# A change to a kernel

A Trainium2 kernel in raw Bass. Each change is traced through the code before it is run; then its result is given, and at the end why.

## The inputs

From the reference program:

~~~python
D_MODEL = 2048
BATCH = 1
SEQ = 256
DEPTH = 1
POOL_WINDOWS = (2, 4, 8, 16)
POOL_GROUPS = 4
POOL_GROUP_DIM = D_MODEL // 16
POOL_WIDTH = POOL_GROUPS * POOL_GROUP_DIM
GDN_HEAD_DIM = 128
GDN_HEADS = (3 * D_MODEL // 8) // GDN_HEAD_DIM
GDN_WIDTH = GDN_HEADS * GDN_HEAD_DIM
GDN_CONV = 4
GDN_CHUNK = 64
LRU_BLOCK_DIM = 128
LRU_WIDTH = D_MODEL - POOL_WIDTH - GDN_WIDTH
LRU_BLOCKS = LRU_WIDTH // LRU_BLOCK_DIM
LRU_CONV = 4
LRU_C = 8.0
IN_SIZES = (POOL_WIDTH, GDN_WIDTH, GDN_WIDTH, GDN_WIDTH, GDN_WIDTH, GDN_HEADS, GDN_HEADS, LRU_WIDTH, LRU_WIDTH)
IN_COLS = POOL_WIDTH + 4 * GDN_WIDTH + 2 * GDN_HEADS + 2 * LRU_WIDTH
D_FF = 3 * D_MODEL
FFN_CONV = 3
EPS = 1e-6
DEPTH_2 = 2
CHUNK = 64
Q_BLOCK = 128
N_BRANCH = 3
BRANCH_WIDTH = D_MODEL // 2
A_NOPE = 128
A_ROPE = 64
A_V = 128
A_HEADS = BRANCH_WIDTH // A_V
A_Q_RANK = D_MODEL // 4
A_KV_RANK = D_MODEL // 8
A_ROPE_THETA = 10000.0
B_DK = 64
B_DV = 128
B_HEADS = BRANCH_WIDTH // B_DV
B_ROT = B_DK // 4
def setup_inputs(seed=0):
    out = dict(first_inputs(seed))
    for name, value in second_inputs(seed + 1).items():
        if name != "x":
            out[name + "_2"] = value
    return out
def setup_inputs(seed=0):
    import zlib
    import numpy as np
    out = dict(_drawn_inputs(seed))
    spreads = {}
    factors = {'norm1_w': 3.225,
     'pool_b': 8.0,
     'gdn_norm_w': 5.776,
     'lru_conv_b': 2.809,
     'lru_ba': 8.0,
     'lru_bx': 8.0,
     'norm2_w': 3.378,
     'g_pre_2': 4.1,
     'a_g_cq_2': 8.0,
     'a_g_ckv_2': 8.0,
     'a_g_q_2': 8.0,
     'a_g_k_2': 8.0,
     'b_g_q_2': 8.0,
     'b_g_k_2': 8.0,
     'b_g_sub_2': 8.0,
     'c_g_q_2': 8.0,
     'c_g_k_2': 8.0,
     'c_rel_bias_2': 4.687}
    for name, (base, spread) in spreads.items():
        noise = np.random.default_rng([zlib.crc32(name.encode()), seed]).standard_normal(out[name].shape)
        drawn = base * np.exp(spread * noise) if base else spread * noise
        out[name] = jnp.asarray(drawn.astype(out[name].dtype))
    for name, factor in factors.items():
        out[name] = (out[name] * factor).astype(out[name].dtype)
    return out
~~~

## The kernel

This version passes the check below. Parts that the changes do not touch are left out, as marked.

~~~python
from contextlib import ExitStack
import concourse.bass as bass
import numpy as np
from concourse import mybir
F32 = mybir.dt.float32
F32R = mybir.dt.float32r
ALU = mybir.AluOpType
ACT = mybir.ActivationFunctionType
LN_EXP = "natural_log_exp_and_others"
GELU_TANH = "gelu_apprx_tanh_and_others"
SIGMOID = "sigmoid_and_others"
P = 128
SEQ = 256
# ... lines 14 to 23 left out
LB = 6
# ... lines 25 to 30 left out
NH = 8
# ... lines 32 to 62 left out
def first_constants():
# ... lines 64 to 67 left out
    for b in (1, 2, 4, 8, 16, 32):
        pair = t // (2 * b)
        low = ((pair[:, None] == pair[None, :]) & ((t // b)[:, None] % 2 == 1) & ((t // b)[None, :] % 2 == 0))
# ... lines 71 to 80 left out
def build_program(nc, t, out):
    with ExitStack() as ctx:
        S = Semaphores(nc)
# ... lines 84 to 86 left out
        def at_least(eng, name, value):
            if isinstance(value, int) and value <= 0:
                return
            eng.wait_ge(S[name], value)
# ... lines 91 to 99 left out
        eps = sb("eps", 1)
# ... lines 101 to 103 left out
        bank = [ctx.enter_context(nc.psum_tensor(f"bank{i}", [P, 512], F32)) for i in range(2)]
# ... lines 105 to 161 left out
        def gained_hi(act, ns, k, gain):
            act.activation(h[:, tile(k), 0:SEQ], x[:, tile(k), :], ACT.Copy, scale=gain).then_inc(S["h_hi"], 1)
# ... lines 164 to 169 left out
        def square_tile(act, j, k, b, gain=None):
            at_least(act, "tile_acc", (KT - 1) * j + k - 1)
            act.activation(sqx[:, b % 2, 0:SEQ].unsqueeze(1), x[:, bass.ds(k, 1), :], ACT.Square).then_inc(S["tile_sq"], 1)
            if gain is not None:
                act.activation(sqx[:, b % 2, SEQ:2 * SEQ].unsqueeze(1), x[:, bass.ds(k, 1), :], ACT.Square, scale=gain).then_inc(S["tile_sq2"], 1)
# ... lines 175 to 197 left out
        def factor_act(act, r, j, out):
            act.wait_ge(S["sum_mm"], j + 1)
            act.activation(out, m[0][:, 0:SEQ], ACT.Ln, bias=eps[:, 0:1], scale=1.0 / D).then_inc(S["norm_r"], 1)
            act.wait_ge(S["norm_r"], r + 1)
            act.activation(out, out, ACT.Exp, scale=-0.5).then_inc(S["norm_r"], 1)
# ... lines 203 to 207 left out
def first_block(nc, t, ctx, S, g):
    sb, at_least = g["sb"], g["at_least"]
    load_unit, split_hi, split_hi_part, split_lo, split_lo_part, unit, unit_tiles, of = (
        g[k] for k in ("load_unit", "split_hi", "split_hi_part", "split_lo", "split_lo_part", "unit", "unit_tiles", "of"))
    x, h, ident, ones, eps = (g[k] for k in ("x", "h", "ident", "ones", "eps"))
    bank, m, shared, mixed = g["bank"], g["m"], g["shared"], g["mixed"]
# ... lines 214 to 217 left out
    with ExitStack() as scope:
# ... lines 219 to 262 left out
        osq, ors = o_sr[:, 0, :], o_sr[:, 1, :]
# ... lines 264 to 278 left out
        pd, py = sig, pre
# ... lines 280 to 302 left out
        def _(pool):
            pool.memset(eps[:, :], EPS).then_inc(S["eps_set"], 1)
# ... lines 305 to 350 left out
        def _(act):
# ... lines 352 to 354 left out
            for c in range(4):
# ... lines 356 to 360 left out
                for e in (2 * c, 2 * c + 1):
                    at_least(act, "norm_add", e - 1)
                    act.activation(sqx[:, e % 2, :], x[:, 2 * e:2 * e + 2, :], ACT.Square).then_inc(S["norm_sq"], 1)
            def first_factor():
# ... lines 365 to 367 left out
                act.activation(rn[:, :], m[0][:, 0:SEQ], ACT.Ln, bias=eps[:, 0:1], scale=1.0 / D).then_inc(S["norm_r"], 1)
                act.wait_ge(S["norm_r"], 1)
                act.activation(rn[:, :], rn[:, :], ACT.Exp, scale=-0.5).then_inc(S["norm_r"], 1)
            def sigmoid(i, b):
                act.wait_ge(S["silu_1p"], 4 * i + b + 1)
                act.activation(sig[:, b, :], sig[:, b, :], ACT.Ln).then_inc(S["silu_ln"], 1)
                act.wait_ge(S["silu_ln"], 4 * i + b + 1)
                act.activation(sig[:, b, :], sig[:, b, :], ACT.Exp, scale=-1.0).then_inc(S["silu_r"], 1)
            def take(i, b):
                act.wait_ge(S["u_done"], 4 * i + b + 1)
                at_least(act, ("k_normed", "k_normed", "kv_tr")[b], i)
                act.activation(pre[:, b, :], sig[:, b, :], ACT.Copy,
                               scale=vec("gdn_conv", i * 12 + 4 * b + 3)).then_inc(S["tap0"], 1)
            def take_z(i):
                act.wait_ge(S["u_done"], 4 * i + 4)
                act.activation(sig[:, 3, :], pre[:, 3, :], ACT.Exp, scale=-1.0).then_inc(S["silu_e"], 1)
            def activate(i, b):
                act.wait_ge(S["conv"], 9 * i + 3 * b + 3)
                act.activation(sig[:, b, :], pre[:, b, :], ACT.Exp, scale=-1.0).then_inc(S["silu_e"], 1)
                sigmoid(i, b)
            def squares(i):
                act.wait_ge(S["silu"], 4 * i + 2)
                act.activation(sq[:, :, :], pre[:, 0:2, :], ACT.Square).then_inc(S["qk_sq"], 1)
# ... lines 391 to 424 left out
            def norm_factor(j):
                act.wait_ge(S["qk_ss"], j + 1)
                act.activation(rs[:, :, :], m[0][:, :].rearrange("p (k s) -> p k s", k=2), ACT.Ln,
                               bias=eps[:, 0:1]).then_inc(S["qk_ln"], 1)
                act.wait_ge(S["qk_ln"], j + 1)
                act.activation(rs[:, :, :], rs[:, :, :], ACT.Exp, scale=-0.5).then_inc(S["qk_rs"], 1)
            def decay_rows(j):
                act.wait_ge(S["grow"], j + 1)
                act.activation(expg[:, :], m[2][:, 0:SEQ], ACT.Exp).then_inc(S["expg"], 1)
            def mix(j, side, more=True):
                side("split")
                act.wait_ge(S["dec"], 2 * j + 2)
                act.activation(dec[:, :], dec[:, :], ACT.Exp).then_inc(S["edec"], 1)
                side(0)
                act.wait_ge(S["kv_tr"], j + 1)
                for k, (src, col) in enumerate(((0, egd), (0, bexpg), (2, beta))):
                    for p in range(2):
                        act.activation(kcols[:, 2 * k + p, :], m[1][:, (src + p) * P:(src + p + 1) * P], ACT.Copy,
                                       scale=col[:, p, bass.ds(j, 1)]).then_inc(S["kcols"], 1)
# ... lines 444 to 450 left out
                act.activation(osq[:, :], m[3][:, 0:SEQ], ACT.Square).then_inc(S["osq"], 1)
                act.wait_ge(S["oss"], j + 1)
                act.activation(ors[:, :], m[4][:, 0:SEQ], ACT.Ln, bias=eps[:, 0:1], scale=1.0 / P).then_inc(S["oln"], 1)
                act.wait_ge(S["oln"], j + 1)
                act.activation(ors[:, :], ors[:, :], ACT.Exp, scale=-0.5).then_inc(S["ors"], 1)
# ... lines 456 to 463 left out
            for b in range(3):
# ... lines 465 to 470 left out
                if b == 1:
                    split_hi(act, 0, 3)
                    act.wait_ge(S["sp_abs"], 1)
                    act.activation(sp_e[:, :], sp_t[:, :], ACT.Exp).then_inc(S["sp_e"], 1)
                    act.activation(beta[:, :, :], ab_sb[:, :, GH:2 * GH],
                                   ACT.Exp, scale=-1.0).then_inc(S["beta_e"], 1)
                    act.activation(na[:, :], vec("a_log"), ACT.Exp).then_inc(S["a_exp"], 1)
# ... lines 478 to 483 left out
            act.activation(bexpg[:, :, :], sums[:, 0:12].rearrange("p (k c) -> p k c", k=2), ACT.Exp).then_inc(S["exp_gc"], 1)
            act.wait_ge(S["gd"], 1)
            act.activation(egd[:, :, :], egd[:, :, :], ACT.Exp).then_inc(S["egd"], 1)
# ... lines 487 to 489 left out
            def gate_exponentials(i):
# ... lines 491 to 495 left out
                for s in range(2):
                    act.wait_ge(S["gate_mm"], 2 * i + s + 1)
                    for k in range(2):
                        act.activation(lg[i][:, s, k, :], m[s][:, k * SEQ:(k + 1) * SEQ], ACT.Exp, scale=-1.0,
                                       bias=neg_b[:, bass.ds(k * LB + 2 * i + s, 1)]).then_inc(S["lru_ge"], 1)
            def decays(i):
                act.wait_ge(S["lru_g1"], i + 1)
                act.activation(lg[i], lg[i], ACT.Ln).then_inc(S["lru_gln"], 1)
                act.wait_ge(S["lru_gln"], i + 1)
                act.activation(lg[i], lg[i], ACT.Exp, scale=-1.0).then_inc(S["lru_g"], 1)
# ... lines 506 to 508 left out
                for s in range(2):
                    act.activation(la[:, s, :], lg[i][:, s, 0, :], ACT.Exp,
                                   scale=decay_cols[:, 2 * i + s:2 * i + s + 1]).then_inc(S["lru_a"], 1)
            def roots(i):
                act.preload_act_table_set(GELU_TANH)
                at_least(act, "lru_bi", i)
                for s in range(2):
                    act.activation(lt[:, s, :], lg[i][:, s, 0, :], ACT.Tanh,
                                   scale=decay_cols[:, LB + 2 * i + s:LB + 2 * i + s + 1]).then_inc(S["lru_t"], 1)
# ... lines 518 to 524 left out
            def conv_tap(i, s):
# ... lines 526 to 528 left out
                act.activation(conv_of[i][:, s, :], lru_in[s], ACT.Identity, bias=vec("lru_cb", blk),
                               scale=vec("lru_conv", blk * 4 + 3)).then_inc(S["ltap0"], 1)
# ... lines 531 to 575 left out
            def ffn_third(third, last):
                n0 = B_FFN + third * FFN_BODIES
                with act.Fori(0, 8) as i:
                    n = n0 + i
                    for s in range(2):
                        pair = third * 16 + 2 * i + s
                        split_hi(act, n, 2 * s + 1)
                        act.wait_ge(S["ff_u"], pair + 1)
                        act.wait_ge(S[f"ff_prod{s}"], third * 8 + i)
                        act.activation(fg[:, s, :], pre[:, s, :], ACT.Copy,
                                       scale=vec("ffn_conv", 3 * pair + 2)).then_inc(S["ftap0"], 1)
                        act.wait_ge(S["fconv"], 2 * pair + 2)
# ... lines 588 to 609 left out
        def _(dve):
# ... lines 611 to 734 left out
            def mix(j, side, more=True):
# ... lines 736 to 796 left out
                dve.wait_ge(S["ors"], j + 1)
                at_least(dve, "mix_hi", j)
                dve.scalar_tensor_tensor(oy[:, :], m[3][:, 0:SEQ], vec("gdn_norm"), ors[:, :], ALU.mult,
# ... lines 800 to 982 left out
            def ffn_third(third, last):
                n0 = B_FFN + third * FFN_BODIES
                with dve.Fori(0, 8) as i:
                    n = n0 + i
                    for s in range(2):
                        pair = third * 16 + 2 * i + s
                        split_lo(dve, n, 2 * s + 1)
                        dve.wait_ge(S["unit_done"], 4 * n + 2 * s + 1)
                        dve.wait_ge(S["fconv"], 2 * pair)
                        scaled(dve, pre[:, s, :], bank[0]).then_inc(S["ff_u"], 1)
                        dve.wait_ge(S["ftap0"], pair + 1)
                        for d in (1, 2):
                            if d > 1:
                                dve.wait_ge(S["fconv"], 2 * pair + d - 1)
                            dve.scalar_tensor_tensor(fg[:, s, d:], pre[:, s, 0:SEQ - d], vec("ffn_conv", 3 * pair + 2 - d),
# ... lines 998 to 1005 left out
                        dve.wait_ge(S["ff_v"], pair + 1)
                        dve.wait_ge(S["ff_gelu"], pair + 1)
# ... lines 1008 to 1027 left out
        def _(pe):
# ... lines 1029 to 1047 left out
            def mix(j, fill):
# ... lines 1049 to 1130 left out
                pe.wait_ge(S["osq"], j + 1)
                pe.matmul(m[4][:, 0:SEQ], ones, osq[:, :], start=True, stop=True).then_inc(S["oss"], 1)
# ... lines 1133 to 1221 left out
            def ffn_third(third, last):
                n0 = B_FFN + third * FFN_BODIES
                with pe.Fori(0, 8) as i:
                    n = n0 + i
                    for s in range(2):
                        pair = third * 16 + 2 * i + s
                        at_least(pe, "ff_u", pair)
# ... lines 1229 to 1231 left out
                        pe.wait_ge(S["ff_v"], pair)
# ... lines 1233 to 1254 left out
L_PRE, L_A, L_B, L_C, L_OUT, L_BODIES = 0, 2, 6, 22, 46, 50
# ... lines 1256 to 1262 left out
BR_A, BR_B, BR_C = 0, 1, 2
# ... lines 1264 to 1284 left out
def hybrid_layers(nc, t, out, ctx, S, g):
    sb, at_least = g["sb"], g["at_least"]
    load_unit, split_hi, split_lo, split_lo_part, unit, unit_tiles, of = (
        g[k] for k in ("load_unit", "split_hi", "split_lo", "split_lo_part", "unit", "unit_tiles", "of"))
    x, h, ident, ones, ones64, eps, shared = (g[k] for k in ("x", "h", "ident", "ones", "ones64", "eps", "shared"))
    bank, m, sqx, tn, rn, mid = (g[k] for k in ("bank", "m", "sqx", "tn", "rn", "mixed"))
# ... lines 1291 to 1293 left out
    with ExitStack() as scope:
# ... lines 1295 to 1321 left out
        osq, ors = tn[:, 1, 0:SEQ], tn[:, 1, SEQ:2 * SEQ]
# ... lines 1323 to 1341 left out
        def head_no(l, br, hd):
            return l * 3 * NH + br * NH + hd
# ... lines 1344 to 1351 left out
        def walk(eng, l, pair_body, head_body, comb_body, latents, pair_hooks, pair_tail, head_hooks, head_tail, table):
# ... lines 1353 to 1355 left out
            def later_pair(i):
                def hooks(k):
                    pair_tail(l, i - 2, k)
                    pair_hooks(l, i - 1, k)
                return hooks
# ... lines 1361 to 1367 left out
            def later_head(br, i):
                def hooks(k):
                    head_hooks(l, br, i - 1, k)
                    head_tail(l, br, i - 2, k)
                return hooks
            def last_head(br, i):
                def hooks(k):
                    if k % 2 == 0:
                        step = 2 * (i % 2) + k // 2
                        if i < 2:
                            later_head(br, NH)(step)
                        else:
                            head_tail(l, br, NH - 1, step)
                return hooks
# ... lines 1382 to 1445 left out
        def _(pool):
# ... lines 1447 to 1456 left out
            for l in range(NL):
# ... lines 1458 to 1481 left out
                def head_squares(br, i):
                    at = 2 * (n0 + (L_B, L_C)[br - BR_B] + i - N_FIRST) + 1
                    low_squares(head_no(l, br, i), split_no(l, br, i), 0, at)
                def head_gate(br, i):
                    gated(head_no(l, br, i), 0, head_no(l, br, i))
                with pool.Fori(0, NH // 2) as i:
                    for e in range(2):
                        T = head_no(l, BR_A, 2 * i + e)
# ... lines 1490 to 1495 left out
                def band_bias(i):
                    pool.wait_ge(S["max0"], 2 * head_no(l, BR_C, i))
                    pool.dma_start(bias_t[:, :], t["bias"][l * NH + i, :, :]).then_inc(S["bias_in"], 16)
# ... lines 1499 to 1510 left out
        def _(act):
            act.preload_act_table_set(LN_EXP)
            def final_factor():
                factor_act(act, 4, 1, r1)
                act.wait_ge(S["final_ms"], 2)
                act.activation(rn[:, :], rn[:, :], ACT.Ln, bias=eps[:, 0:1]).then_inc(S["norm_r"], 1)
                act.wait_ge(S["norm_r"], 7)
                act.activation(rn[:, :], rn[:, :], ACT.Exp, scale=-0.5).then_inc(S["norm_r"], 1)
            def z_take(n, b, e):
                act.wait_ge(S[f"bank{b % 2}"], 2 * (n - N_FIRST) + b // 2 + 1)
                act.activation(sig[:, e, :], pre[:, 7 + e, :], ACT.Exp, scale=-1.0).then_inc(S["z_e"], 1)
            def z_sigmoid(T, e):
                act.wait_ge(S["z_1p"], T + 1)
                act.activation(sig[:, e, :], sig[:, e, :], ACT.Ln).then_inc(S["z_ln"], 1)
                act.wait_ge(S["z_ln"], T + 1)
                act.activation(sig[:, e, :], sig[:, e, :], ACT.Exp, scale=-1.0).then_inc(S["z_sig"], 1)
            def squares(T, k, src, dst):
                act.wait_ge(S["h_ss"], T)
                act.activation(dst[:, k, :], src, ACT.Square).then_inc(S["h_sq"], 1)
            def norm(br, T, B=None):
                act.wait_ge(S["h_ss"], T + 1)
                act.wait_ge(S["qk_n"], 2 * T)
                if br == BR_B:
                    act.wait_ge(S["b_rope"], 3 * B)
                act.activation(rs, m[0][:, :].rearrange("p (k s) -> p k s", k=2), ACT.Ln, bias=eps[:, 0:1],
                               scale=1.0 / (64 if br == BR_B else P)).then_inc(S["h_ln"], 1)
                act.wait_ge(S["h_ln"], T + 1)
                act.activation(rs, rs, ACT.Exp, scale=-0.5).then_inc(S["h_rs"], 1)
            def v_copy(T, V, src, dst):
                act.wait_ge(S["v_tr"], V + 1)
                act.wait_ge(S["o_mm"], T)
                act.activation(dst, src, ACT.Copy).then_inc(S["v_tok"], 1)
            def exponentials(br, T, B):
                for c in range(2 if br == BR_B else 1):
                    act.wait_ge(S[f"neg_max{c}"], (B if c else T) + 1)
                    for k, (a, b) in enumerate(((0, P), (P, 3 * P))):
                        act.activation(sc[:, c, a:b], sc[:, c, a:b], ACT.Exp, bias=stat[:, 0, 2 * c + k:2 * c + k + 1],
                                       accum_out=stat[:, 1, 2 * c + k:2 * c + k + 1]).then_inc(S[f"prob{c}"], 1)
            def p_copy(T):
                act.wait_ge(S["p_tr"], T + 1)
                act.wait_ge(S["o_mm"], T)
                act.activation(p_t[:, :], m[5][:, 0:3 * P], ACT.Copy).then_inc(S["p_t"], 1)
            def out_squares(T, B):
                act.wait_ge(S["o_mm"], T + 1)
                act.wait_ge(S["b_ss"], B)
                act.activation(osq, m[2][:, 0:SEQ], ACT.Square).then_inc(S["b_sq"], 1)
            def out_norm(B):
                act.wait_ge(S["b_ss"], B + 1)
                act.wait_ge(S["b_on"], B)
                act.activation(ors, m[1][:, 0:SEQ], ACT.Ln, bias=eps[:, 0:1], scale=1.0 / P).then_inc(S["b_ln"], 1)
                act.wait_ge(S["b_ln"], B + 1)
                act.activation(ors, ors, ACT.Exp, scale=-0.5).then_inc(S["b_rs"], 1)
            def out_hi(T, slot):
                act.wait_ge(S["o_gated"], T + 1)
                act.activation(mid[:, slot, 0:SEQ], oy[:, :].unsqueeze(1), ACT.Copy).then_inc(S["hi_out"], 1)
            def pair_hooks(l, j, k):
                T, pair = head_no(l, BR_A, 2 * j), l * (NH // 2) + j
                if k == 0:
                    norm(BR_A, T)
                    for b in range(2):
                        act.wait_ge(S[f"bank{b}"], 2 * (base(l) - N_FIRST) + 2 * (L_A + j) + 2)
                    squares(T + 1, 0, pre[:, 1, :], sq)
                    squares(T + 1, 1, pre[:, 4, :], sq)
                elif k == 1:
                    norm(BR_A, T + 1)
                    v_copy(T, v_no(l, BR_A, j), m[4][:, :].rearrange("p (e s) -> p e s", e=2), v_tok[:, :, :])
                    exponentials(BR_A, T, None)
                elif k == 2:
                    p_copy(T)
                    exponentials(BR_A, T + 1, None)
                else:
                    p_copy(T + 1)
            def pair_tail(l, j, k):
                if k == 0:
                    out_hi(head_no(l, BR_A, 2 * j), place(BR_A, 2 * j))
                elif k == 1:
                    out_hi(head_no(l, BR_A, 2 * j + 1), place(BR_A, 2 * j + 1))
            def head_hooks(l, br, j, k):
                T, B = head_no(l, br, j), b_no(l, j)
                if k == 0:
                    norm(br, T, B)
                elif k == 1:
                    z_sigmoid(T, 0)
                elif k == 2:
                    v_copy(T, v_no(l, br, j), m[0][:, 0:SEQ], v_tok[:, 0, :])
                    exponentials(br, T, B)
            def head_tail(l, br, j, k):
                T, B = head_no(l, br, j), b_no(l, j)
                if k == 0:
                    p_copy(T)
                elif k == 1 and br == BR_B:
                    out_squares(T, B)
                elif k == 2 and br == BR_B:
                    out_norm(B)
                elif k == 3:
                    out_hi(T, place(br, j))
            def pair_body(l, i, hooks):
# ... lines 1608 to 1632 stand in the diff
                    z_sigmoid(T + b - 2, b - 2)
            def head_body(l, br, i, hooks):
                n, T = base(l) + (L_B, L_C)[br - 1] + i, head_no(l, br, i)
                for b in range(4):
                    split_hi(act, n + (b + 1) // 4, (b + 1) % 4)
                    hooks(b)
                    if b < 2:
                        act.wait_ge(S[f"bank{b}"], 2 * (n - N_FIRST) + 1)
                        squares(T, b, pre[:, 3 * b, :], sq_hi)
                    elif b == 3:
                        z_take(n, 3, 0)
            def gate_exponential(l, br, i, s):
                act.activation(sg[:, s, :], sg[:, s, :], ACT.Exp, scale=-1.0).then_inc(S["gate_e"], 1)
            def gate_sigmoid(l, br, i, s):
                at = shared_gate_no(l, br, i, s) + 1
                act.wait_ge(S["gate_1p"], at)
                act.activation(sg[:, s, :], sg[:, s, :], ACT.Ln).then_inc(S["gate_ln"], 1)
                act.wait_ge(S["gate_ln"], at)
                act.activation(sg[:, s, :], sg[:, s, :], ACT.Exp, scale=-1.0).then_inc(S["gate_sig"], 1)
            def comb_body(l, br, i, hooks, split_y=False):
                n = base(l) + L_COMB[br] + i
                for b in range(4):
                    split_hi(act, n + (b + 1) // 4, (b + 1) % 4, (HALF, UNIT)[b % 2])
                    hooks(b)
                    if b % 2 == 0:
                        continue
                    act.wait_ge(S["bank0"], 2 * (n - N_FIRST) + b // 2 + 1)
                    if shares_unit(br, i):
                        gate_exponential(l, br, i, b // 2)
                        gate_sigmoid(l, br, i, b // 2)
                    else:
                        act.activation(sg[:, b // 2, :], sg[:, b // 2, :], ACT.Sigmoid).then_inc(S["gate_sig"], 1)
                if split_y:
                    act.wait_ge(S["y_done"], l * 2 * KT + KT + 2 * i + 2)
                    act.activation(mid[:, bass.ds(2 * i + 8, 2), 0:SEQ], y[:, bass.ds(2 * i, 2), :], ACT.Copy).then_inc(S["y_hi"], 1)
            for l in range(NL):
                n0 = base(l)
                act.preload_act_table_set(LN_EXP)
                def latent_square(b):
                    if b < 6:
                        act.wait_ge(S[f"bank{b % 2}"], 2 * l * L_BODIES + b // 2 + 1)
                    else:
                        act.wait_ge(S["kr_raw"], l + 1)
                    act.activation(y[:, 8 + b, :], y[:, b, :], ACT.Square).then_inc(S["lat_sq"], 1)
                def latent_factor(part):
                    src, width = ((m[0][:, 0:SEQ], 4 * P), (m[0][:, SEQ:2 * SEQ], 2 * P), (m[1][:, 0:SEQ], 64))[part]
                    act.wait_ge(S["lat_ss"], 3 * l + part + 1)
                    act.activation(lat_rs[:, part, :], src, ACT.Ln, bias=eps[:, 0:1], scale=1.0 / width).then_inc(S["lat_ln"], 1)
                    act.wait_ge(S["lat_ln"], 3 * l + part + 1)
                    act.activation(lat_rs[:, part, :], lat_rs[:, part, :], ACT.Exp, scale=-0.5).then_inc(S["lat_rs"], 1)
                def latent_hi(part):
                    at, n = LATENT[part]
                    act.wait_ge(S["lat_n"], 7 * l + at + n)
                    act.activation(mid[:, LAT + at:LAT + at + n, 0:SEQ], y[:, 8 + at:8 + at + n, :], ACT.Copy).then_inc(S["lat_hi"], 1)
                for b in range(8):
                    cols = {5: HALF, 6: HALF}.get(b, UNIT)
                    split_hi(act, n0 + (b + 1) // 4, (b + 1) % 4, cols)
                    if 1 <= b <= 6:
                        latent_square(b - 1)
                    if b == 6:
                        latent_factor(0)
                    elif b == 7:
                        latent_hi(0)
                    if l == 0 and b == 0:
                        final_factor()
                    if b == 4:
                        act.wait_ge(S["lam_ss"], l + 1)
                        act.activation(lam[:, 2:4], m[1][:, 0:2], ACT.Exp).then_inc(S["lam_e"], 1)
                def latents(k):
                    if k == 0:
                        latent_square(6)
                        latent_factor(1)
                    elif k == 1:
                        latent_hi(1)
                        latent_factor(2)
                walk(act, l, pair_body, head_body, comb_body, latents, pair_hooks, pair_tail, head_hooks, head_tail,
                     act.preload_act_table_set)
                split_hi(act, n0 + L_OUT, 1)
                act.preload_act_table_set(LN_EXP)
                act.wait_ge(S["y_done"], (l + 1) * 2 * KT)
# ... lines 1713 to 1730 left out
        def _(dve):
            def final_factor():
                dve.wait_ge(S["norm_r"], 6)
                dve.scalar_tensor_tensor(rn[:, :], m[0][:, SEQ:2 * SEQ], 1.0 / D, r1, ALU.mult, ALU.mult).then_inc(S["final_ms"], 1)
                dve.wait_ge(S["final_ms"], 1)
                dve.tensor_tensor(rn[:, :], rn[:, :], r1, ALU.mult).then_inc(S["final_ms"], 1)
                dve.wait_ge(S["norm_r"], 8)
                dve.tensor_tensor(rn[:, :], rn[:, :], r1, ALU.mult).then_inc(S["norm_r"], 1)
            def z_one(T, e):
                dve.wait_ge(S["z_e"], T + 1)
                dve.tensor_scalar(sig[:, e, :], sig[:, e, :], 1e18, 1.0, ALU.min, ALU.add).then_inc(S["z_1p"], 1)
            def norm(l, br, T, B, e):
                dve.wait_ge(S["h_rs"], T + 1)
                dve.wait_ge(S["score0"], T)
                gk = vec(l, ("ak_n", "bk", "ck_h")[br])
                gi = (0, 2, 3)[br]
                q_dst, k_dst = (rope[:, 0, :], rope[:, 1, :]) if br == BR_B else (qk[:, 3, :], qk[:, 2, :])
                dve.scalar_tensor_tensor(q_dst, pre[:, e, :], gq[:, gi:gi + 1], rs[:, 0, :], ALU.mult, ALU.mult).then_inc(S["qk_n"], 1)
                dve.scalar_tensor_tensor(k_dst, pre[:, 3 + e, :], gk, rs[:, 1, :], ALU.mult, ALU.mult).then_inc(S["qk_n"], 1)
            def rotate(T, B):
                dve.wait_ge(S["score1"], B)
                dve.wait_ge(S["qk_n"], 2 * T + 2)
                dve.memset(stat[:, 3, 2:3], 0.0)
                dve.stream_shuffle(rs, rope, B_PARTNERS).then_inc(S["b_rot"], 1)
                dve.wait_ge(S["b_rot"], B + 1)
                dve.tensor_tensor(rs, rs, sin_b.unsqueeze(1).broadcast_to([P, 2, SEQ]), ALU.mult).then_inc(S["b_sin"], 1)
                dve.tensor_tensor(rope, rope, cos_b.unsqueeze(1).broadcast_to([P, 2, SEQ]), ALU.mult).then_inc(S["b_cos"], 1)
                dve.wait_ge(S["b_sin"], B + 1)
                dve.wait_ge(S["b_cos"], B + 1)
                for k, r in enumerate((slice(0, 64), slice(64, P))):
                    dve.tensor_tensor(qk[r, k, :], rope[r, 0, :], rs[r, 0, :], ALU.add).then_inc(S["b_rope"], 1)
                dve.tensor_tensor(qk[:, 2, :], rope[:, 1, :], rs[:, 1, :], ALU.add).then_inc(S["b_rope"], 1)
            def maxima(br, T, B):
                dve.wait_ge(S["p_tr"], T)
                for c in range(2 if br == BR_B else 1):
                    cnt = B if c else T
                    dve.wait_ge(S[f"score{c}"], cnt + 1)
                    if br == BR_C:
                        dve.wait_ge(S["bias_ok"], B + 1)
                    msk = bias_t if br == BR_C else mask
                    dve.memset(stat[:, 3, c:c + 1], 0.0)
                    for k, (a, b) in enumerate(((0, P), (P, 3 * P))):
                        ins = dve.tensor_tensor_reduce(sc[:, c, a:b], m[3 + c][:, a:b], msk[:, a:b], 1.0, -3.0e38, ALU.add,
                                                       ALU.max, stat[:, 2, 2 * c + k:2 * c + k + 1])
                        ins.then_inc(S[f"max{c}"], 1)
                    dve.wait_ge(S[f"max{c}"], 2 * cnt + 2)
                    dve.tensor_scalar(stat[:, 0, 2 * c:2 * c + 2], stat[:, 2, 2 * c:2 * c + 2], -1.0, None, ALU.mult).then_inc(S[f"neg_max{c}"], 1)
            def divide(br, T, B):
                dve.wait_ge(S["prob0"], 2 * T + 2)
                if br == BR_B:
                    dve.wait_ge(S["prob1"], 2 * B + 2)
                nstat = 4 if br == BR_B else 2
                dve.reciprocal(stat[:, 2, 0:nstat], stat[:, 1, 0:nstat]).then_inc(S["recip"], 1)
                dve.wait_ge(S["recip"], T + 1)
                if br == BR_B:
                    dve.tensor_scalar(stat[:, 2, 2:4], stat[:, 2, 2:4], lam[:, 4:5], None, ALU.mult).then_inc(S["b_lam"], 1)
                    dve.wait_ge(S["b_lam"], B + 1)
                for k, (a, b) in enumerate(((0, P), (P, 3 * P))):
                    dve.tensor_scalar(sc[:, 0, a:b], sc[:, 0, a:b], stat[:, 2, k:k + 1], None, ALU.mult).then_inc(S["p_norm"], 1)
                if br == BR_B:
                    dve.wait_ge(S["p_norm"], 2 * T + 2)
                    for k, (a, b) in enumerate(((0, P), (P, 3 * P))):
                        dve.scalar_tensor_tensor(sc[:, 0, a:b], sc[:, 1, a:b], stat[:, 2, 2 + k:3 + k], sc[:, 0, a:b],
                                                 ALU.mult, ALU.add).then_inc(S["b_diff"], 1)
            def gate_out(br, T, B, e):
                dve.wait_ge(S["o_mm"], T + 1)
                dve.wait_ge(S["lo_out"], T)
                dve.wait_ge(S["hi_out"], T)
                if br == BR_B:
                    dve.wait_ge(S["b_rs"], B + 1)
                    dve.scalar_tensor_tensor(oy[:, :], m[2][:, 0:SEQ], gq[:, 4:5], ors, ALU.mult, ALU.mult).then_inc(S["b_on"], 1)
                    dve.wait_ge(S["b_on"], B + 1)
                dve.wait_ge(S["z_silu"], T + 1)
                dve.tensor_tensor(oy[:, :], oy[:, :] if br == BR_B else m[2][:, 0:SEQ], zs[:, e, :], ALU.mult).then_inc(S["o_gated"], 1)
            def out_lo(T, slot):
                dve.wait_ge(S["hi_out"], T + 1)
                dve.wait_ge(S["o_gated"], T + 1)
                dve.tensor_tensor(mid[:, slot, SEQ:2 * SEQ], oy[:, :].unsqueeze(1), mid[:, slot, 0:SEQ].bitcast(F32),
                                  ALU.subtract).then_inc(S["lo_out"], 1)
            def pair_turn(pair):
                dve.wait_ge(S["qr_n"], pair + 1)
                dve.memset(stat[:, 3, 2:3], 0.0)
                dve.stream_shuffle(rope[:, 1, :], rope[:, 0, :], A_PARTNERS).then_inc(S["qr_rot"], 1)
# ... lines 1814 to 1821 stand in the diff
            def pair_hooks(l, j, k):
# ... lines 1823 to 1829 stand in the diff
                    divide(BR_A, T, None)
                elif k == 2:
                    maxima(BR_A, T + 1, None)
                    divide(BR_A, T + 1, None)
                else:
                    gate_out(BR_A, T, None, 0)
            def pair_tail(l, j, k):
                T = head_no(l, BR_A, 2 * j)
                if k == 0:
                    out_lo(T, place(BR_A, 2 * j))
                    gate_out(BR_A, T + 1, None, 1)
                elif k == 1:
                    out_lo(T + 1, place(BR_A, 2 * j + 1))
            def divides_at(br, j):
                last = isinstance(j, int) and j == NH - 1
                return 2 if br == BR_B and not last else 3
            def head_hooks(l, br, j, k):
                T, B = head_no(l, br, j), b_no(l, j)
                if k == 0:
                    norm(l, br, T, B, 0)
                    z_one(T, 0)
                    if br == BR_B:
                        rotate(T, B)
                elif k == 1:
                    return
                elif k == 2:
                    maxima(br, T, B)
                if k == divides_at(br, j):
                    divide(br, T, B)
            def head_tail(l, br, j, k):
                T, B = head_no(l, br, j), b_no(l, j)
                if k == 2:
                    gate_out(br, T, B, 0)
                elif k == 3:
                    out_lo(T, place(br, j))
            def pair_body(l, i, hooks):
                n, pair = base(l) + L_A + i, l * (NH // 2) + i
                for b in range(4):
                    if b < 3:
                        split_lo(dve, n, b + 1, {1: UQ, 2: HALF}.get(b, UNIT))
                        hooks(b)
                    else:
                        split_lo_part(dve, n + 1, 0, 0)
                        hooks(b)
                        split_lo_part(dve, n + 1, 0, 1)
                    if b in (1, 2):
                        z_one(head_no(l, BR_A, 2 * i + b - 1), b - 1)
                    elif b == 3:
                        dve.wait_ge(S["qr_rs"], pair + 1)
# ... lines 1879 to 1884 stand in the diff
            def head_body(l, br, i, hooks):
                n, T = base(l) + (L_B, L_C)[br - 1] + i, head_no(l, br, i)
                for b in range(4):
                    split_lo(dve, n + (b + 1) // 4, (b + 1) % 4)
                    hooks(b)
                    if b < 2:
                        first_b = br == BR_B and isinstance(i, int) and i == 0 and b == 0
                        dve.wait_ge(S["qk_n"], 2 * T - 2 if first_b else 2 * T)
                    elif b == 2:
                        dve.wait_ge(S["v_tr"], v_no(l, br, i))
                    else:
                        at_least(dve, "z_silu", T)
                    evict(dve, n, b, pre[:, (0, 3, 5, 7)[b], :])
            def comb_body(l, br, i, hooks, split_y=False):
                n = base(l) + L_COMB[br] + i
                for b in range(4):
                    split_lo(dve, n + (b + 1) // 4, (b + 1) % 4, (HALF, UNIT)[b % 2])
                    hooks(b)
                    s = b // 2
                    if b % 2 == 0:
                        dve.wait_ge(S["bank1"], 2 * (n - N_FIRST) + s - 1)
                        evict(dve, n, b, sg[:, s, :])
                        continue
                    if shares_unit(br, i):
                        dve.wait_ge(S["gate_e"], shared_gate_no(l, br, i, s) + 1)
                        dve.tensor_scalar(sg[:, s, :], sg[:, s, :], 1e18, 1.0, ALU.min, ALU.add).then_inc(S["gate_1p"], 1)
                    dve.wait_ge(S["gate_sig"], gate_no(l, br, i, s) + 1)
                    dve.wait_ge(S["unit_done"], 4 * n + b + 1)
                    j = bass.ds(2 * i + s, 1)
                    if br == BR_A:
                        dve.tensor_tensor(y[:, j, :], sg[:, s, :].unsqueeze(1), bank[1][:, 0:SEQ].unsqueeze(1), ALU.mult).then_inc(S["bank1"], 1)
                    else:
                        dve.tensor_tensor(yt[:, s, :], sg[:, s, :], bank[1][:, 0:SEQ], ALU.mult).then_inc(S["bank1"], 1)
                        dve.wait_ge(S["bank1"], 2 * (n - N_FIRST) + s + 1)
                        dve.tensor_tensor(y[:, j, :], y[:, j, :], yt[:, s, :].unsqueeze(1), ALU.add).then_inc(S["y_done"], 1)
                if split_y:
                    dve.wait_ge(S["y_done"], l * 2 * KT + KT + 2 * i + 2)
                    dve.wait_ge(S["y_hi"], 6 * l + i + 1)
                    two = bass.ds(2 * i + 8, 2)
                    dve.tensor_tensor(mid[:, two, SEQ:2 * SEQ], y[:, bass.ds(2 * i, 2), :], mid[:, two, 0:SEQ].bitcast(F32),
                                      ALU.subtract).then_inc(S["y_lo"], 1)
            for l in range(NL):
                n0 = base(l)
                def gains():
                    dve.wait_ge(S["v2_in"], 16)
                    dve.wait_ge(S["lam0_in"], 16)
                    for k, (name, scale) in enumerate((("aq_n", A_SCALE), ("aq_r", A_SCALE), ("bq", B_SCALE), ("cq_h", C_SCALE))):
                        dve.tensor_scalar(gq[:, k:k + 1], vec(l, name), scale, None, ALU.mult).then_inc(S["gq"], 1)
                    dve.tensor_scalar(gq[:, 4:5], vec(l, "bsub"), lam0[:, l, 1:2], None, ALU.mult).then_inc(S["gq"], 1)
                    lv = vec(l, "lam")
                    dve.tensor_tensor(lam[:, 0:2], lv[:, 0:4:2], lv[:, 1:4:2], ALU.mult).then_inc(S["lam_p"], 1)
                def lambdas():
                    dve.wait_ge(S["lam_e"], l + 1)
                    dve.tensor_tensor(lam[:, 4:5], lam[:, 3:4], lam[:, 2:3], ALU.subtract).then_inc(S["lam_d"], 1)
                    dve.wait_ge(S["lam_d"], 2 * l + 1)
                    dve.tensor_tensor(lam[:, 4:5], lam[:, 4:5], lam0[:, l, 0:1], ALU.subtract).then_inc(S["lam_d"], 1)
                    dve.wait_ge(S["lam_d"], 2 * l + 2)
                def latent_normed(part):
                    dve.wait_ge(S["lat_rs"], 3 * l + part + 1)
                    gains_of = (vec(l, "cq"), vec(l, "ckv"), vec(l, "ak_r"))[part]
                    at, n = LATENT[part]
                    for k in range(n):
                        dve.scalar_tensor_tensor(y[:, 8 + at + k, :], y[:, at + k, :], gains_of[:, k:k + 1], lat_rs[:, part, :],
                                                 ALU.mult, ALU.mult).then_inc(S["lat_n"], 1)
                def latent_lo(part):
                    at, n = LATENT[part]
                    two = slice(LAT + at, LAT + at + n)
                    dve.wait_ge(S["lat_hi"], 2 * l + part + 1)
                    dve.wait_ge(S["lat_n"], 7 * l + at + n)
                    dve.tensor_tensor(mid[:, two, SEQ:2 * SEQ], y[:, 8 + at:8 + at + n, :], mid[:, two, 0:SEQ].bitcast(F32),
                                      ALU.subtract).then_inc(S["lat_lo"], 1)
                for b in range(8):
                    n = n0 + b // 4
                    split_lo(dve, n0 + (b + 1) // 4, (b + 1) % 4, {5: HALF, 6: HALF}.get(b, UNIT))
                    if b == 0:
                        if l == 0:
                            final_factor()
                        dve.wait_ge(S["norm_r"], 2 * l + 9)
                    elif b == 1:
                        gains()
# ... lines 1965 to 2017 left out
        def _(pe):
# ... lines 2019 to 2071 left out
            def pair_hooks(l, j, k):
                T, pair = head_no(l, BR_A, 2 * j), l * (NH // 2) + j
                if k == 0:
                    norm(T)
                elif k == 1:
# ... lines 2077 to 2080 left out
                    pe.wait_ge(S["qr_rope"], 2 * pair + 2)
# ... lines 2082 to 2088 left out
            def pair_tail(l, j, k):
                if k == 0:
                    product(head_no(l, BR_A, 2 * j + 1), v_no(l, BR_A, j), 1)
            def head_hooks(l, br, j, k):
                T, B = head_no(l, br, j), b_no(l, j)
# ... lines 2094 to 2100 left out
            def head_tail(l, br, j, k):
                T, B = head_no(l, br, j), b_no(l, j)
# ... lines 2103 to 2106 left out
                elif k == 2 and br == BR_B:
                    pe.wait_ge(S["b_sq"], B + 1)
                    pe.matmul(m[1][:, 0:SEQ], ones, osq, start=True, stop=True).then_inc(S["b_ss"], 1)
            def pair_body(l, i, hooks):
                n, pair = base(l) + L_A + i, l * (NH // 2) + i
                for b in range(4):
                    hooks(b)
                    if b == 3:
                        pe.wait_ge(S["qr_sq"], pair + 1)
                        pe.matmul(m[1][:, SEQ:2 * SEQ], ones64, osq, start=True, stop=True).then_inc(S["qr_ss"], 1)
# ... lines 2117 to 2129 left out
            def head_body(l, br, i, hooks):
                n = base(l) + (L_B, L_C)[br - 1] + i
                for b in range(4):
                    hooks(b)
                    free(n, b)
                    unit(pe, n, b, of(h), [(bank[b % 2][:, 0:SEQ], 0, KT, True, True)])
            def comb_body(l, br, i, hooks, split_y=False):
                n = base(l) + L_COMB[br] + i
                for b in range(4):
                    hooks(b)
# ... lines 2140 to 2143 left out
                    if b == 1:
                        pe.wait_ge(S["lo_out"], head_no(l, br, NH))
                    unit(pe, n, b, of(mid, SLOT[br]), [(bank[1][:, 0:SEQ], 0, 8, True, True)])
            for l in range(NL):
# ... lines 2148 to 2158 left out
                for b in range(8):
# ... lines 2160 to 2163 left out
                    if b == 6:
                        latent_sum(0)
                        at_least(pe, "max0", 2 * head_no(l, BR_A, 0))
# ... lines 2167 to 2241 left out
def layer_layout(i):
    cat = np.concatenate
    full, kr, uq, ukv, br, v2, bias = [], [], [], [], [], [rows(i["final_norm_w"], KT)], []
    cuts = np.cumsum([0, 512, 256, 64] + [1024] * 5 + [1024] * 4 + [3 * D])
    for l in range(NL):
# ... lines 2247 to 2275 left out
        bias.append(cat([rel[:, np.clip(q - k[:, 0:P] + near, 0, last)], rel[:, np.clip(P + q - k + near, 0, last)]], 2))
    start = np.array([[0.8 - 0.6 * np.exp(-0.3 * l), 1.0 - (0.8 - 0.6 * np.exp(-0.3 * l))] for l in range(NL)], np.float32)
    return {"w2": np.stack(full), "w_kr": np.stack(kr), "w_uq": np.stack(uq), "w_ukv": np.stack(ukv),
            "w_br": np.stack(br), "v2": cat(v2, 1), "bias": cat(bias),
# ... lines 2280 to 2294 left out
~~~

## The check

Each version is built for the chip and then run in the instruction-level simulator with its race detector on. The run must end, and the outputs must be finite and agree with the reference within bounds. A version can fail by a data race, a semaphore race, a deadlock, NaN or inf, wrong values, a read of memory that it has not written, or a refusal by the build. The simulator fills memory that was never written with NaN and refuses most reads of bytes that still belong to an earlier tile.

## Change 1, to the kernel above

~~~diff
--- before.py
+++ after.py
@@ -1608,25 +1608,27 @@
                 n, pair = base(l) + L_A + i, l * (NH // 2) + i
                 T = head_no(l, BR_A, 2 * i)
                 for b in range(4):
+                    if b == 3:
+                        hooks(b)
                     split_hi(act, n + (b + 1) // 4, (b + 1) % 4, {1: UQ, 2: HALF}.get(b, UNIT))
-                    hooks(b)
-                    if b == 3:
-                        act.wait_ge(S["qr_ss"], pair + 1)
-                        act.activation(ors, m[1][:, SEQ:2 * SEQ], ACT.Ln, bias=eps[:, 0:1], scale=1.0 / 64).then_inc(S["qr_ln"], 1)
-                        act.wait_ge(S["qr_ln"], pair + 1)
-                        act.activation(ors, ors, ACT.Exp, scale=-0.5).then_inc(S["qr_rs"], 1)
+                    if b < 3:
+                        hooks(b)
                     if b < 2:
                         z_take(n, b, b)
                         continue
                     act.wait_ge(S["unit_done"], 4 * n + b + 1)
                     if b == 2:
                         act.wait_ge(S["qk_n"], 2 * T)
+                        act.activation(osq, m[1][:, 0:SEQ], ACT.Square).then_inc(S["qr_sq"], 1)
                         act.activation(pre[:, 2, :], m[1][:, 0:SEQ], ACT.Copy).then_inc(S["qr_pre"], 1)
-                        act.activation(osq, m[1][:, 0:SEQ], ACT.Square).then_inc(S["qr_sq"], 1)
                         squares(T, 0, bank[0][:, 0:SEQ], sq)
                         act.activation(pre[:, 0:2, :], bank[0][:, :].rearrange("p (k s) -> p k s", k=2), ACT.Copy).then_inc(S["bank0"], 1)
                     else:
                         squares(T, 1, bank[1][:, 0:SEQ], sq)
+                        act.wait_ge(S["qr_ss"], pair + 1)
+                        act.activation(ors, m[1][:, SEQ:2 * SEQ], ACT.Ln, bias=eps[:, 0:1], scale=1.0 / 64).then_inc(S["qr_ln"], 1)
+                        act.wait_ge(S["qr_ln"], pair + 1)
+                        act.activation(ors, ors, ACT.Exp, scale=-0.5).then_inc(S["qr_rs"], 1)
                         act.wait_ge(S["v_tr"], v_no(l, BR_A, i))
                         act.activation(pre[:, 3:5, :], bank[1][:, :].rearrange("p (k s) -> p k s", k=2), ACT.Copy).then_inc(S["k_pre"], 1)
                         act.activation(pre[:, 5:7, :], m[4][:, :].rearrange("p (k s) -> p k s", k=2), ACT.Copy).then_inc(S["bank1"], 1)
@@ -1814,8 +1816,9 @@
                 dve.wait_ge(S["qr_rot"], pair + 1)
                 dve.tensor_tensor(rope[:, 1, :], rope[:, 1, :], sin_a, ALU.mult).then_inc(S["qr_s"], 1)
                 dve.tensor_tensor(rope[:, 0, :], rope[:, 0, :], cos_a, ALU.mult).then_inc(S["qr_s"], 1)
-            def pair_rope(pair):
+            def pair_rope(T, pair):
                 dve.wait_ge(S["qk_zero"], 1)
+                at_least(dve, "score0", T)
                 dve.wait_ge(S["qr_s"], 2 * pair + 2)
                 for k, r in enumerate((slice(0, 64), slice(64, P))):
                     dve.tensor_tensor(qk[r, k, :], rope[r, 0, :], rope[r, 1, :], ALU.add).then_inc(S["qr_rope"], 1)
@@ -1823,7 +1826,6 @@
                 T, pair = head_no(l, BR_A, 2 * j), l * (NH // 2) + j
                 if k == 0:
                     norm(l, BR_A, T, None, 0)
-                    pair_rope(pair)
                 elif k == 1:
                     norm(l, BR_A, T + 1, None, 1)
                     maxima(BR_A, T, None)
@@ -1879,6 +1881,7 @@
                         dve.wait_ge(S["qr_pre"], pair + 1)
                         dve.scalar_tensor_tensor(rope[:, 0, :], pre[:, 2, :], gq[:, 1:2], ors, ALU.mult, ALU.mult).then_inc(S["qr_n"], 1)
                         pair_turn(pair)
+                        pair_rope(head_no(l, BR_A, 2 * i), pair)
                     if b < 2:
                         at_least(dve, "z_silu", head_no(l, BR_A, 2 * i))
                         evict(dve, n, b, pre[:, 7 + b, :])
~~~

### Trace

1. Hunks in order.
- ACT `pair_body`: at b=3 `hooks(b)` moves ahead of `split_hi`. The Ln/Exp block (`ors`, `m[1][:, SEQ:2 * SEQ]`, `qr_ss`, `qr_ln`, `qr_rs`) moves behind the `unit_done` wait and `squares(T, 1, ...)`. At b=2 Square (`osq`, `qr_sq`) and Copy (`pre[:, 2, :]`, `qr_pre`) swap; both read `m[1][:, 0:SEQ]`.
- DVE `pair_rope` gains `T` and `at_least(dve, "score0", T)`.
- Its call leaves `pair_hooks` k=0.
- The call appears in DVE `pair_body` b=3 with `T = 2i` (l=0). It writes `qk[:, 0:2, :]`, reads `rope`, increments `qr_rope`.

2. Swap at b=2: PSUM collision on `m[1]`? PE runs `pe.wait_ge(S["qr_sq"], pair + 1)` and then writes `m[1][:, SEQ:2 * SEQ]`. Before, `qr_sq` came from the later of the two readers of `m[1]`. Now the Copy follows, and PE never waits on `qr_pre` in the printed lines. Columns 0:256 are read and 256:512 written: disjoint bytes, with 512 fp32 columns being one 2 KiB bank. The Trainium skill, "PSUM — Partial Sum Buffer", states that a TensorE write and a ScalarE read in the same bank and quadrant collide even at disjoint columns.

3. Does PE's `hooks(3)`, issued before that matmul, order it after the Copy? For i≥1, ACT now runs `hooks(3)` = `p_copy(T + 1)` after b=2, and PE's k=3 hook lines are left out. At i=0 the hooks are `latents`, whose ACT version does nothing at k=2, 3. The printed PE path at pair 0 is `hooks(3)`, wait `qr_sq` ≥ 1, matmul into `m[1]`. ACT increments `qr_sq` to 1 on the Square, then starts the Copy from the same bank. No printed wait covers it, so the matmul can overlap the Copy on all 128 partitions. The same gap stands at pairs 1, 2, 3 (`qr_sq` ≥ 2, 3, 4).

4. Is `m[1]` really one bank? Its allocation is left out, but `m[0][:, :].rearrange("p (k s) -> p k s", k=2)` matches `rs` with s=SEQ, and `m[1]` is indexed to `2 * SEQ`, so 512 fp32 columns per tensor. ACT reading it with PE writing it places it in PSUM. Both halves share the bank if the tensor is bank-aligned like `bank`.

5. Moved Ln/Exp: deadlock? ACT at b=3 now waits `unit_done` ≥ 4n+4 before producing `qr_rs`. For that unit PE needs `split_lo` of (n, 3), done by DVE at b=2, and `qr_sq`, done by ACT at b=2. DVE issues `split_lo_part(dve, n + 1, 0, 1)` before `wait_ge(S["qr_rs"], pair + 1)`, so no split hides behind `qr_rs`. `qr_ss` precedes unit 3 in PE order. No printed cycle. `ors` is written after `qr_ss` ≥ pair+1; the previous DVE read of `ors` is followed on DVE by `norm`, whose `qk_n` ACT awaits at b=2 (2T = 4 at i=1), and by the waits on `qr_n` in `pair_turn`. That closes the overwrite.

6. The later Ln read of `m[1][:, 256:512]` against PE's next write to `m[1]`: for pairs 0 to 2, next is unit 2 of body i+1. Before it PE passes `qr_rope` ≥ 2·pair+2 in hook k=1, which descends from `qr_rs` through `qr_n`, `qr_rot`, `qr_s`. For pair 0 that is `qr_rope` ≥ 2, ordered. `squares(T, 1, ...)` waits `h_ss` ≥ T, as before.

7. `hooks(3)` before `split_hi(n+1, 0)`: `p_copy` waits `p_tr` ≥ T+1 and `o_mm` ≥ T. PE reaches its `hooks(3)` before unit (n+1, 0), so the delayed split does not feed those counts in the printed order. `split_hi`'s own waits are left out.

8. Earlier `pair_rope`: write over `qk[:, 0:2, :]` while PE still scores the previous pair? i=0: T=0, wait skipped, `qk_zero` ≥ 1 covers the zeroing. i=1: `score0` ≥ 2, heads 0 and 1 scored; DVE's `maxima(BR_A, T + 1)` at k=2 already waited for 2. i=3: `score0` ≥ 6, met alike. l=1, i=0: T=24, equal to all heads of layer 0 including branch C. Reachable and sufficient. `rope` is ready by `qr_s` ≥ 2·pair+2. Counts of `qr_rope` stay two per pair. The next write of `rope[:, 0, :]` comes a body later, after `norm` and its awaited chain. Operands are unchanged, both inputs starting on partition 0 or 64 together. Removed with the call: waits on `qk_zero` and `qr_s`, both carried along.

9. Weighing. The DVE move is closed by the new `score0` wait, and no deadlock shows. The open fault is step 3: the Copy out of `m[1]` lost its cover from `qr_sq`, leaving an ACT read and a PE write in one bank unordered, first at l=0, pair 0. It escapes only if unprinted PE lines add an order or the detector tracks bytes rather than banks. The forecast is a PSUM bank conflict reported as a data race.

Verdict before the run: it fails with a data race (chance of passing: 35 in 100).

### Result

The version failed with a data race.

~~~text
PsumBankConflict: PSUM bank conflict (core 0): PE WRITE(m1) and the earlier Activation READ(m1) both use PSUM bank 3, partitions 0-31, and nothing orders them: the earlier instruction is Activation instruction #947 and engine PE is only synchronized with Activation instructions through #946.
Prior Instruction I-7934 : ACT Activation out=[dt.float32@pre2_set+512:[[2304, 128], [1, 256]]] in=[dt.float32@m1_set:[[512, 128], [1, 256]], 0, 1, 0] func=ActivationFunctionType.Copy  update:S[qr_pre]++1
Current Instruction I-14997 :  PE Matmult wait:S[qr_sq]>=1 out=[dt.float32@m1_set+256:[[512, 128], [1, 256]]] in=[dt.float32@tn_set+512:[[1024, 128], [1, 256]], dt.float32@shared_set+256:[[384, 128], [1, 128]]] start_tensor_calc=True stop_tensor_calc=True tile_size=(128, 128) tile_position=(0, 0)  update:S[qr_ss]++1
~~~

## Trying a fix

Steps 2 and 3 found it: Activation #947 is the Copy of `m[1][:, 0:SEQ]` raising `qr_pre`; PE, at `qr_sq` ≥ 1, knows #946, the Square. The PE matmul into bank 3 must also await `qr_pre`; this keeps the change's Square-first order.

~~~diff
--- before.py
+++ after.py
@@ -2116,4 +2116,5 @@
                     hooks(b)
                     if b == 3:
+                        pe.wait_ge(S["qr_pre"], pair + 1)
                         pe.wait_ge(S["qr_sq"], pair + 1)
                         pe.matmul(m[1][:, SEQ:2 * SEQ], ones64, osq, start=True, stop=True).then_inc(S["qr_ss"], 1)
~~~

`qr_pre` rises once per pair, as `qr_sq` does, so `pair + 1` covers both reads before the matmul at every pair. The Copy follows the Square on ACT without a new wait, so no cycle arises; the next rise follows `qr_ss` of this pair, after the PE wait. What remains is a second fault in the moved hooks, the moved Ln/Exp or the earlier `pair_rope`, where left-out split and hook lines matter. Their printed counts close, so passing is likely. Chance of passing: 82 in 100.

The patched version passed the check.

The run confirms that the added `qr_pre` wait orders the matmul behind the Copy; the patched version was not run on a chip. It cures the fault. It rules out the overlap of the Copy with the matmul, which was the fault itself, and keeps every line of the change. The `qr_sq` wait now adds no order of its own. Issuing the Copy ahead of the Square on ACT is another place to mend, at the price of the change's Square-first order.

## Why change 1 failed

The deciding rule is in the Trainium skill, "PSUM — Partial Sum Buffer": two engines in one bank and quadrant collide even at disjoint columns.

Before the change the Copy came first. That page describes ScalarE's queue as strict FIFO and engine-attached increments as firing on completion, so `qr_sq` from the later reader covered both.

A chip would be harmed whenever the two overlap: the page reports `PSUM_COLLISION`, status 1004, and mostly wrong data for the reader, here the Copy. This version on a chip: not run.

The trace in hindsight. Steps 2 and 3 decided it, and for pair 0 they hold.

The message settles the doubts of steps 4 and 9: `m1` has 512-column rows in one bank, for these two instructions the detector works by bank and partitions rather than by bytes, and no unprinted PE wait covers the Copy at pair 0. Step 3's gap at pairs 1, 2, 3 rested on PE's left-out k=3 hook; the message reports pair 0 and does not settle it. Steps 5 and 7 rested on the unprinted `split_hi` and unit waits, step 6 on the unprinted PE write of `m[1]`. The patched version keeps the moved Ln/Exp block, the earlier `hooks(3)` and the earlier `pair_rope`, so the simulator finds no fault there.

To carry over. When two reads of one PSUM bank on an engine are swapped, check that the next PE write to that bank, in the same quadrants, is ordered after the last of them, even where the write goes to other columns. A wait on the increment of that last read does it, and so does any other wait that covers its completion.
